# A change to a kernel

A Trainium2 kernel in raw Bass. Each change is traced through the code before it is run; then its result is given, and at the end why.

## The inputs

From the reference program:

~~~python
D_MODEL = 1024
BATCH = 1
SEQ = 256
DEPTH = 2
MEM_LEN = 256
SB_HEADS = 8
SB_HEAD_DIM = 64
SB_WIDTH = SB_HEADS * SB_HEAD_DIM
SB_BLOCK = 128
GDN_HEADS = 4
GDN_HEAD_DIM = 128
GDN_WIDTH = GDN_HEADS * GDN_HEAD_DIM
GDN_CHUNK = 64
CONV_WIDTH = 4
MIX_WIDTH = SB_WIDTH + GDN_WIDTH
OFF_SB = 3 * SB_WIDTH
OFF_GQKV = OFF_SB + 3 * GDN_WIDTH
OFF_GZ = OFF_GQKV + GDN_WIDTH
OFF_GA = OFF_GZ + GDN_HEADS
N_IN = OFF_GA + GDN_HEADS
XATTN_HEADS = 4
XATTN_HEAD_DIM = D_MODEL // XATTN_HEADS
D_FF = 2816
RMS_EPS = 1e-6
L2_EPS = 1e-6
F32 = jnp.float32
HEAD_DIM = 64
ROPE_DIM = HEAD_DIM // 4
ROPE_THETA = 500000.0
Q_BLOCK = 128
NEG_INF = -1e30
POS_BIG = 1e30
MOBA_HEADS = 6
MOBA_BLOCK = 256
MOBA_TOPK = 3
NSA_HEADS = 4
NSA_CMP_LEN = 32
NSA_CMP_STRIDE = 16
NSA_CMP_HIDDEN = 4 * HEAD_DIM
NSA_SLC_BLOCK = 64
NSA_SLC_TOPN = 16
NSA_WINDOW = 512
FOX_HEADS = 6
N_BRANCH = 3
MOBA_W = MOBA_HEADS * HEAD_DIM
NSA_W = NSA_HEADS * HEAD_DIM
FOX_W = FOX_HEADS * HEAD_DIM
def setup_inputs(seed=0):
    out = dict(first_inputs(seed))
    for name, value in second_inputs(seed + 1).items():
        if name != "x":
            out[name + "_2"] = value
    return out
def setup_inputs(seed=0):
    import zlib
    import numpy as np
    out = dict(_drawn_inputs(seed))
    spreads = {}
    factors = {'ffn1_norm': 4.082,
     'sb_out_norm': 3.547,
     'gdn_out_norm': 5.709,
     'xattn_norm': 8.0,
     'mem_norm': 8.0,
     'ffn2_norm': 6.21,
     'norm_g_2': 6.303,
     'b_gate_2': 8.0,
     'moba_qk_g_2': 8.0,
     'nsa_q_g_2': 8.0,
     'nsa_k_g_2': 8.0,
     'fox_qk_g_2': 8.0,
     'cmp_pe_2': 4.578}
    for name, (base, spread) in spreads.items():
        noise = np.random.default_rng([zlib.crc32(name.encode()), seed]).standard_normal(out[name].shape)
        drawn = base * np.exp(spread * noise) if base else spread * noise
        out[name] = jnp.asarray(drawn.astype(out[name].dtype))
    for name, factor in factors.items():
        out[name] = (out[name] * factor).astype(out[name].dtype)
    return out
~~~

## The kernel

This version passes the check below. Parts that the changes do not touch are left out, as marked.

~~~python
from contextlib import ExitStack, contextmanager
import numpy as np
import concourse.bass as bass
from concourse import mybir
F32 = mybir.dt.float32
F32R = mybir.dt.float32r
ALU = mybir.AluOpType
AF = mybir.ActivationFunctionType
AX = mybir.AxisListType.X
P = 128
T = 256
D = 1024
KD = D // P
LAYERS = 2
FF = 2816
KF = FF // P
EPS = 1e-6
BLOCKS = 16
SLAB = BLOCKS * P
RING = 5
ENC_SLABS, DEC_SLABS = 100, 40
ENC_ROUNDS, DEC_ROUNDS = ENC_SLABS // RING, DEC_SLABS // RING
SLABS = LAYERS * (ENC_SLABS + DEC_SLABS)
SB_HEADS, GH = 8, 4
XH = 4
LEVELS = 7
NH = 4
NCMP = (T - 32) // 16 + 1
TRI = 3 * P
BIG = 1e30
HEAD_LEN, BODY = 7, 5
BODIES = (KF - HEAD_LEN) // BODY
HALF = BLOCKS // 2
HALVES, AHEAD = 5, 3
FFN_SLABS = 3 * KF * KD // BLOCKS
assert BODY == RING and 2 * BODY % HALVES == 0 and HALF == KD and RING == HALVES
PAIRS, ROPED = 8, 5
class Columns:
    def __init__(self, **widths):
        self.at, n = {}, 0
        for name, w in widths.items():
            self.at[name] = (n, n + w)
            n += w
        self.n = n
    def __call__(self, table, name):
        a, b = self.at[name]
        return table[:, a:b]
CONST = Columns(ones=P, eps=1, pad=7, ident=P, bones=P, le=P, ge=P, level=LEVELS * P, rot=P, sbm=TRI, sbn=TRI, causal=TRI,
                cmpn=2 * NCMP, cmpm=2 * NCMP, cos=T, sin=T, final=KD)
FIRST = P + 8
ENC = Columns(g_ffn1=KD, g_mix=KD, g_x=KD, g_mem=KD, g_ffn2=KD, conv=48, g_sb=4, g_gdn=1, alog=GH, dt=GH, wab=KD * 8)
DEC = Columns(g_n=KD, wgf=KD * 18, bgate=24, qkg=2 * PAIRS, pe=32, w2k=256, w2v=128, kcg=1, bf=6)
SHARED = dict(x_hi="qk", w_hi="m_sq", w_lo="m_n", x_lo="za", part_used="v_full",
# ... lines 54 to 59 left out
    def __init__(self, old=None):
        self.old, self.now = old, {}
    def total(self, path, sig):
        return self.old.now.get((path, sig), 0)
    def before(self, path, sig):
        return self.old.now.get((path, sig, "before"), 0)
class Worker:
    def __init__(self, eng, name, sems, counts):
        self.e, self.name, self.sems, self.c = eng, name, sems, counts
        self.stack = [(("all",), None)]
        self.done, self.waited, self.names = [{}], [{}], [{}]
        self.last = None
    @contextmanager
    def scope(self, name, times=None):
        k = self.names[-1].get(name, 0)
        self.names[-1][name] = k + 1
        path = self.stack[-1][0] + (f"{name}{k}",)
        for sig, n in self.done[-1].items():
            self.c.now[(path, sig, "before")] = n
        for level in (self.names, self.done, self.waited):
            level.append({})
        if times is None:
            self.stack.append((path, None))
            yield None
        else:
            with self.e.Fori(0, times) as i:
                self.stack.append((path, i))
                yield i
        self.stack.pop()
        self.waited.pop()
        self.names.pop()
        inner = self.done.pop()
        for sig, n in inner.items():
            self.c.now[(path, sig)] = n
            self.done[-1][sig] = self.done[-1].get(sig, 0) + n * (times or 1)
        if self.last:
            self.last = (self.last[0], len(self.stack), self.done[-1].get(self.last[0], 0))
    def wait(self, sig, k=0):
        sig = SHARED.get(sig, sig)
        if k <= self.waited[-1].get(sig, -99):
            return
        self.waited[-1][sig] = k
        if not self.c.old:
            return
        v = k
        for path, _ in self.stack[1:]:
            v += self.c.before(path, sig)
        fixed = v
        for path, reg in self.stack[1:]:
            if reg is not None and self.c.total(path, sig):
                v = reg * self.c.total(path, sig) + v
        if isinstance(v, int) and v == 0:
            return
        assert fixed >= 0, (self.name, sig, k, self.stack[-1][0])
        self.e.wait_ge(self.sems(sig), v)
    def tell(self, ins, sig=None):
        sig = SHARED.get(sig, sig) or self.name + "_step"
        ins.then_inc(self.sems(sig), 1)
        self.done[-1][sig] = self.done[-1].get(sig, 0) + 1
        self.last = (sig, len(self.stack), self.done[-1][sig])
    def own(self):
        sig, depth, n = self.last
        self.wait(sig, n if depth == len(self.stack) else 0)
def build_program(nc, counts, arrays, out):
    with ExitStack() as ctx:
        def sb(name, *shape):
            return ctx.enter_context(nc.sbuf_tensor(name, [P, *shape], F32))
        made = {}
        def sems(name):
            if name not in made:
                made[name] = ctx.enter_context(nc.semaphore(name))
            return made[name]
        bank = [ctx.enter_context(nc.psum_tensor(f"bank{i}", [P, 512], F32)) for i in range(8)]
# ... lines 133 to 136 left out
        sq = sb("sq", KD, T)
        rstd = sb("rstd", T)
        enc_par, dec_par = sb("enc_par", LAYERS, ENC.n), sb("dec_par", LAYERS, DEC.n)
        epar, dpar = sb("epar", ENC.n), sb("dpar", DEC.n)
        def C(name):
            return CONST(const, name)
        def tiles(ap, n):
            return ap.rearrange("p (a b) -> p a b", a=n)
        def repeat(ap, n):
            return ap.unsqueeze(1).broadcast_to([ap.shape[0], n, ap.shape[1]])
        def spread(ap, n):
            return ap.unsqueeze(2).broadcast_to([ap.shape[0], ap.shape[1], n])
        ident, ones, bones, le = C("ident"), C("ones"), C("bones"), C("le")
# ... lines 150 to 153 left out
        def take(*shape):
            n = int(np.prod(shape))
            v = arena[:, at[0]:at[0] + n]
            at[0] += n
            assert at[0] <= room, (at, room)
            if len(shape) == 2:
                return v.rearrange("p (a b) -> p a b", a=shape[0])
            if len(shape) == 3:
                return v.rearrange("p (a b c) -> p a b c", a=shape[0], b=shape[1])
            return v
        def parts(name, n):
            n0 = at[0] + -(arena_at // 4 + at[0]) % 8
            at[0] = n0 + 2 * n
            assert at[0] <= room, (at, room)
            return [nc.alloc_sbuf_tensor_at(f"{name}_{s}", [P, n], F32R, offset=arena_at + 4 * (n0 + i * n))
                    for i, s in enumerate(("hi", "lo"))]
# ... lines 170 to 219 left out
            def __init__(self, w, base):
                self.w, self.base, self.n, self.loop, self.first = w, base, 0, None, False
                self.start = self.told = 0
            def block(self, wide=1):
                slab, pos = divmod(self.n, BLOCKS)
                assert pos + wide <= BLOCKS
                if pos == 0:
                    rnd = self.base + slab // RING
                    if self.loop is not None:
                        rnd = rnd + self.loop
                    self.w.e.wait_ge(sems(f"slab_ready{slab % RING}"), rnd * 16 + 16)
                    self.first = True
                self.n += wide
                return ring[:, slab % RING, pos * P:(pos + wide) * P]
        def block_parts(w):
            half, pos = divmod(w.n - w.start, HALF)
            w.first = w.first or w.n % BLOCKS == 0
            w.n += 1
            c = (half % HALVES * HALF + pos) * P
            return [x[:, c:c + P] for x in w_parts] + [pos == 0, half + 1 - w.told]
        def mm(pe, out_, lhsT, rhs, start=True, stop=True, tell=None, stream=None):
            ins = nc.tensor.matmul(out_, lhsT, rhs, start=start, stop=stop, skip_group_check=True)
            if stream is not None and stream.first:
                assert tell is None
                pe.tell(ins, "slab_used")
                stream.first = False
            elif tell:
                pe.tell(ins, tell)
        def transpose(pe, out_, in_, tell=None):
            n = in_.shape[0]
            ins = nc.tensor.transpose(out_, in_, ident[0:n, 0:n])
            if tell:
                pe.tell(ins, tell)
        def project(pe, w, rhs, nk, b, tell, each=None, half=2, part=None):
            for j in range(half) if part is None else (part,):
                for k in range(nk):
                    if each:
                        pe.wait(each, k + 1)
                    blk = w.block()
                    mm(pe, bank[b][:, j * T:(j + 1) * T], blk, rhs[:, k, :], k == 0, k == nk - 1,
                       tell if (j == half - 1 and k == nk - 1) else None, w)
        def project_split(pe, w, rhs, nk, b, tell, each=None):
            for j in range(2):
                o = bank[b][:, j * T:(j + 1) * T]
                for k in range(nk):
# ... lines 265 to 269 left out
                    x_hi, x_lo = (x[:, k * T:(k + 1) * T] for x in rhs)
                    mm(pe, o, w_hi, x_hi, k == 0, False, None, w)
                    mm(pe, o, w_hi, x_lo, False, False, "part_used" if fresh else None)
                    mm(pe, o, w_lo, x_hi, False, k == nk - 1, tell if (j == 1 and k == nk - 1) else None)
        def project_tokens(pe, w, lhs, b, wide, lo, tell, each=None, ks=range(KD)):
            for k in ks:
                if each:
                    pe.wait(each, k + 1)
                blk = w.block(wide)
                for t in range(2):
                    mm(pe, bank[b + t][:, lo:lo + wide * P], lhs[:, k, t * P:(t + 1) * P], blk, k == 0, k == KD - 1,
                       tell if k == KD - 1 else None, w)
        def act(a, dst, src, func, tell=None, **kw):
            a.tell(nc.scalar.activation(dst, src, func, **kw), tell)
        def rsqrt(a, dst, src, scale, tell, after_ln=None):
            act(a, dst, src, AF.Ln, after_ln, bias=C("eps"), scale=scale)
            a.own()
            act(a, dst, dst, AF.Exp, tell, scale=-0.5)
        def tt(d, out_, a, b, op, tell=None):
            d.tell(d.e.tensor_tensor(out_, a, b, op), tell)
        def ts(d, out_, a, s1, op0, s2=None, op1=None, tell=None):
            if op1 is None:
                d.tell(d.e.tensor_scalar(out_, a, s1, None, op0), tell)
            else:
                d.tell(d.e.tensor_scalar(out_, a, s1, s2, op0, op1), tell)
        def stt(d, out_, a, s, b, op0, op1, tell=None):
            d.tell(nc.vector.scalar_tensor_tensor(out=out_, in0=a, scalar=s, in1=b, op0=op0, op1=op1), tell)
        def sigmoid_tail(d, e, tell=None):
            ts(d, e, e, 1.0, ALU.add)
            d.own()
            d.tell(nc.vector.reciprocal(e, e), tell)
            d.own()
        def norm_pe(pe):
            for k in range(KD):
                pe.wait("x_sq", k // 2 + 1)
                mm(pe, bank[7][:, 0:T], ones, sq[:, k, :], k == 0, k == KD - 1, "x_sum" if k == KD - 1 else None)
        def norm_act(a, between=lambda: None):
            a.wait("h", 0)
            for j in range(4):
                act(a, sq[:, 2 * j:2 * j + 2, :], h[:, 2 * j:2 * j + 2, :], AF.Square, "x_sq")
            between()
            a.wait("x_sum", 1)
            rsqrt(a, rstd[:, :], bank[7][:, 0:T], 1.0 / D, "x_rstd")
        def norm_dve(d, gain, dst, tell="x_n"):
            d.wait("x_rstd", 1)
            for k in range(KD):
                stt(d, dst[:, k, :], h[:, k, :], gain[:, k:k + 1], rstd[:, :], ALU.mult, ALU.mult, tell)
        def add_residual(d, banks, scale, full):
            for j, b in enumerate(banks):
                d.wait(full, j + 1)
                hj = h[:, 2 * j:2 * j + 2, :]
                stt(d, hj, tiles(bank[b][:, :], 2), scale, hj, ALU.mult, ALU.add, "h")
        block = ctx.enter_context(nc.Block())
        @block.sync
        def _(e):
            sp = Worker(e, "sp", sems, counts)
            for dst, src in ((h[:, :, :], arrays["x"]), (const[:, 0:FIRST], arrays["const"][:, 0:FIRST]),
                             (enc_par[:, :, :], arrays["enc"])):
                e.dma_start(dst, src).then_inc(sems("loaded"), 16)
            for s in range(RING):
                e.dma_start(ring[:, s, :], arrays["w"][s]).then_inc(sems(f"slab_ready{s}"), 16)
            for dst, src in ((const[:, FIRST:], arrays["const"][:, FIRST:]), (memT, arrays["mem"]),
                             (dec_par[:, :, :], arrays["dec"])):
                e.dma_start(dst, src).then_inc(sems("loaded_rest"), 16)
            with e.Fori(1, SLABS // RING) as r:
                for s in range(RING):
                    e.wait_ge(sems("slab_used"), r * RING + (s - RING + 2))
                    e.dma_start(ring[:, s, :], arrays["w"][r * RING + s]).then_inc(sems(f"slab_ready{s}"), 16)
            sp.wait("h", 1 + LAYERS * 16 + KD + LAYERS * 4)
            e.dma_start(out, h[:, :, :]).then_inc(sems("stored"), 16)
            e.wait_ge(sems("stored"), 16)
        def ffn_pe(pe, w):
            with pe.scope("ffn"):
                norm_pe(pe)
                w.start = w.n
                for f in range(HEAD_LEN):
                    if f >= 5:
                        pe.wait("ff", f - 4)
                    project_split(pe, w, x_parts, KD, f % 5, "gu_full", "x_lo" if f == 0 else None)
                with pe.scope("body", BODIES):
                    w.told = 2 * HEAD_LEN + AHEAD
                    for f in range(BODY):
                        pe.wait("ff", f - 3)
                        project_split(pe, w, x_parts, KD, (HEAD_LEN + f) % 5, "gu_full")
                w.told = 0
                w.n = w.start + KF * BLOCKS
                for b in (5, 6, 7, 0):
                    project_split(pe, w, a_parts, KF, b, "down_full", "ff" if b == 5 else None)
        def mixer_pe(pe, w):
            with pe.scope("mix"):
# ... lines 360 to 369 left out
                for k in range(KD):
                    pe.wait("m_sq", k // 2 + 1)
                    mm(pe, bank[7][:, 0:T], ones, sq[:, k, :], k == 0, k == KD - 1, "m_sum" if k == KD - 1 else None)
                def scores(i):
                    b, o = 2 + i % 2, (i % 2) * 64
                    q, k = qT[o:o + 64, i // 2, :], kT[o:o + 64, i // 2, :]
                    pe.wait("qk", 4)
                    if i >= 2:
                        pe.wait("z_sb", i - 1)
                    mm(pe, bank[b][:, 0:T], k[:, 0:P], q)
                    mm(pe, bank[b][:, T:TRI], k[:, P:T], q[:, P:T], tell="z_full")
                def sums(i):
                    b, s = 4 + i % 2, spm[:, i % 2, :]
                    pe.wait("v_sb", 2)
                    pe.wait("sp_sb", i + 1)
                    if i >= 2:
                        pe.wait("c_out", i - 1)
                    mm(pe, bank[b][:, 0:T], C("ge"), s[:, 0:T], stop=False)
                    mm(pe, bank[b][:, P:T], ones, s[:, T:TRI], start=False)
                    mm(pe, bank[b][:, T:TRI], C("ge"), s[:, T:TRI], tell="c_full")
                def values(i):
                    b, o, a = 6 + (i // 2) % 2, (i % 2) * 64, am[:, i % 2, :]
                    pe.wait("ab", 1)
                    pe.wait("m_rstd", 1)
                    pe.wait("a_sb", i + 1)
                    if i >= 4 and i % 2 == 0:
                        pe.wait("o_out", i // 2 - 1)
                    mm(pe, bank[b][o:o + 64, 0:T], vS[:, 0, i * 64:i * 64 + 64], a[:, 0:T], stop=False)
                    mm(pe, bank[b][o:o + 64, P:T], vS[:, 1, i * 64:i * 64 + 64], a[:, T:TRI], start=False,
                       tell="o_full" if i % 2 else "o_half")
# ... lines 400 to 414 left out
                def filler(n=1):
                    for _ in range(n):
                        if not left:
                            return
                        j = left.pop(0)
                        if j < 8:
                            if j in (0, 2):
                                pe.wait("g_out", 7 + j // 2)
                            elif j % 2 == 0:
                                pe.wait("f_out", j // 2 - 1)
                            project(pe, w, memn, KD, j // 2 % 2, "f_full", "m_n", part=j % 2)
                        else:
                            g, k = divmod(j - 8, KD)
                            pe.wait("f_out", 4 + 2 * g)
                            project_tokens(pe, w, memn, 0, 4, 0, "f_full", ks=(k,))
# ... lines 430 to 472 left out
                def cut(a, i):
                    return a[:, i * P:(i + 1) * P]
                def four(b, c, lhs, rhs, tell):
                    for i in range(GH):
                        mm(pe, cut(bank[b], i), cut(lhs, c * GH + i), cut(rhs, c * GH + i), tell=tell if i == GH - 1 else None)
# ... lines 478 to 510 left out
                for i in range(GH):
                    b, o = 6 + i // 2, (i % 2) * T
                    mm(pe, bank[b][:, o:o + P], cut(vn[:, 0, :], i), qkd[:, i, :])
                    mm(pe, bank[b][:, o + P:o + T], ss[:, i, :], qg[:, i, :], stop=False)
                    mm(pe, bank[b][:, o + P:o + T], cut(vn[:, 1, :], i), qkd[:, GH + i, :], start=False,
                       tell="go_full" if i % 2 else None)
                for j in range(2):
                    pe.wait("go_sq", j + 1)
                    mm(pe, bank[2 + j][:, :], ones, sq[:, 2 * j:2 * j + 2, :], tell="gs_full")
                filler(24)
                pe.wait("mixed", 6)
                for b in (4, 5, 0, 1):
                    if b == 0:
                        pe.wait("f_out", 8)
                    project(pe, w, mix, KD, b, "w_full")
        def cross_pe(pe, w):
            with pe.scope("cross"):
# ... lines 528 to 548 left out
                                          px[:, j % 2, t * T + m * P:t * T + (m + 1) * P],
                                          "t_full" if t == 1 and m == 1 else None)
                    if i >= 2:
                        j = i - 2
                        pe.wait("pt", j + 1)
                        if j:
                            pe.wait("xo", j)
                        for d in range(2):
                            for m in range(2):
                                mm(pe, bank[7][:, d * T:(d + 1) * T], vx[:, m, j * T + d * P:j * T + (d + 1) * P],
                                   ptx[:, j % 2, m * T:(m + 1) * T], m == 0, m == 1, "o_full" if d == 1 and m == 1 else None)
                pe.wait("xo", XH)
                for b in range(4):
                    project(pe, w, xo, KD, b, "w_full")
        def hybrid_pe(pe, w):
            with pe.scope("hybrid"):
                norm_pe(pe)
                for i in range(PAIRS + 2):
                    if i < PAIRS:
                        if i >= 2:
                            pe.wait("q_sq", i - 1)
                        project(pe, w, xn, KD, i % 2, "qk_full", "x_n")
                    if 1 <= i <= PAIRS:
                        pe.wait("q_sq", i)
                        if i >= 3:
# ... lines 574 to 608 left out
                def filler(n=2):
                    for _ in range(n):
                        if not left:
                            return
                        j, s = divmod(left.pop(0), 2)
                        if s == 0:
                            if j < 2:
                                pe.wait("z_out", 3 + j)
                            else:
                                pe.wait("gl_e", 2 * (j - 1))
                        project(pe, w, xn, KD, j % 2, "gl_full", part=s)
# ... lines 620 to 649 left out
                def scores(i):
                    kind, q, k, o, o2 = UNITS[i][:5]
                    b = 2 + i % 2
                    if i >= 2:
                        pe.wait("s_out", i - 1)
                    Q, K = qn[o:o + 64, q, :], qn[o:o + 64, k, :]
                    mm(pe, bank[b][:, 0:P], Q[:, 0:P], K[:, 0:P])
                    mm(pe, bank[b][:, P:TRI], Q[:, P:T], K, tell="s_full")
                def forget_rows(i):
                    j = i - FOX0
                    pe.wait("fm", j + 1)
                    if j:
                        pe.wait("nmf", j)
                    pe.wait("kcs_ln", 1)
                    mm(pe, bank[5][:, 0:T], ones, fm[:, j % 2, 0:T], stop=False)
                    mm(pe, bank[5][:, P:T], ones, fm[:, j % 2, T:TRI], start=False, tell="row_full")
                def turn(i):
                    pe.wait("pn", 2 * i + 2)
                    if i:
                        pe.wait("pt", i)
                    p = p2[:, i % 2, :]
                    transpose(pe, bank[4][:, 0:P], p[:, 0:P])
                    transpose(pe, bank[4][:, P:T], p[:, P:T])
                    transpose(pe, bank[4][:, T:TRI], p[:, T:TRI], "t_full")
# ... lines 674 to 716 left out
                for b in (6, 7, 0, 1):
                    project(pe, w, mg, KD, b, "w_full")
        @block.tensor
        def _(e):
            pe = Worker(e, "pe", sems, counts)
            e.wait_ge(sems("loaded"), 48)
            with pe.scope("encoder", LAYERS) as l:
                w = Stream(pe, l * ENC_ROUNDS)
                ffn_pe(pe, w)
                mixer_pe(pe, w)
                cross_pe(pe, w)
                ffn_pe(pe, w)
                assert w.n == ENC_SLABS * BLOCKS, w.n
            with pe.scope("final"):
                norm_pe(pe)
            with pe.scope("decoder", LAYERS) as l:
                w = Stream(pe, l * DEC_ROUNDS + LAYERS * ENC_ROUNDS)
                hybrid_pe(pe, w)
                assert w.n == DEC_SLABS * BLOCKS, w.n
        def ffn_act(a, rnd, slab0):
            def high(u, rnd, told=0):
                slab, c = slab0 + u // 2, u % HALVES * HALF * P
                if u % 2 == 0:
                    a.e.wait_ge(sems(f"slab_ready{slab % RING}"), (rnd + slab // RING) * 16 + 16)
                if u >= HALVES:
                    a.wait("part_used", u - HALVES + 2 - told)
                act(a, w_parts[0][:, c:c + HALF * P], ring[:, slab % RING, u % 2 * HALF * P:(u % 2 + 1) * HALF * P],
                    AF.Copy, "w_hi")
            def silu(f, k):
                a.wait("gu_full", k)
                act(a, ebuf[:, f % 5, :], bank[f % 5][:, 0:T], AF.Silu, "ff_e")
            with a.scope("ffn"):
                norm_act(a, lambda: [high(u, rnd) for u in range(AHEAD)])
                for k in range(KD):
                    a.wait("x_n", k + 1)
                    act(a, x_parts[0][:, k * T:(k + 1) * T], xn[:, k, :], AF.Copy, "x_hi")
                for f in range(HEAD_LEN):
                    if f:
                        silu(f - 1, f)
                    for u in range(2 * f + AHEAD, 2 * f + AHEAD + 2):
                        high(u, rnd)
                with a.scope("body", BODIES) as i:
                    for f in range(HEAD_LEN, HEAD_LEN + BODY):
                        silu(f - 1, f - HEAD_LEN)
                        for u in range(2 * f + AHEAD, 2 * f + AHEAD + 2):
                            high(u, i + rnd, 2 * HEAD_LEN)
                silu(KF - 1, KF)
                for u in range(2 * KF + AHEAD, 3 * KF):
                    high(u, rnd)
        def mixer_act(a):
            with a.scope("mix"):
                a.e.wait_ge(sems("loaded_rest"), 48)
                norm_act(a)
                for j in range(4):
                    a.wait("qk_full", j + 1)
                    act(a, (qT if j < 2 else kT)[:, 2 * (j % 2):2 * (j % 2) + 2, :], tiles(bank[j][:, :], 2), AF.Copy, tell="qk")
                for j in range(4):
                    act(a, sq[:, 2 * j:2 * j + 2, :], memT[:, 2 * j:2 * j + 2, :], AF.Square, "m_sq")
                for t in range(2):
                    a.wait("v_full", t + 1)
# ... lines 777 to 780 left out
                a.wait("x_n", KD)
                rsqrt(a, rstd[:, :], bank[7][:, 0:T], 1.0 / D, "m_rstd")
                a.wait("za", 2)
                act(a, zl, za, AF.Abs)
# ... lines 785 to 791 left out
                def head(i):
                    b, u = 2 + i % 2, i % 2
                    a.wait("z_full", i + 1)
                    if i >= 2:
                        a.wait("c_out", i - 1)
                    act(a, sa[:, u, :], bank[b][:, 0:TRI], AF.Abs, scale=0.125)
                    act(a, zs[:, u, :], bank[b][:, 0:TRI], AF.Copy, "z_sb", scale=0.125)
                    a.own()
                    act(a, sa[:, u, :], sa[:, u, :], AF.Exp, scale=-1.0)
                    a.own()
                    act(a, sl[:, u, :], sa[:, u, :], AF.Ln, "l_sb", bias=1.0)
                def weights(i):
                    a.wait("d_sb", i + 1)
                    if i >= 2:
                        a.wait("o_full" if i % 2 else "o_half", (i - 2) // 2 + 1)
                    act(a, am[:, i % 2, :], sl[:, i % 2, :], AF.Exp, "a_sb")
                def output(j):
                    a.wait("o_full", j + 1)
                    act(a, yo[:, j, :], bank[6 + j % 2][:, 0:T], AF.Copy, "o_out")
# ... lines 811 to 820 left out
                            act(a, raw[:, 2 * i:2 * i + 2, 3:T + 3], src, AF.Copy, "g_out")
                        else:
                            act(a, zT[:, 2 * (i - 6):2 * (i - 6) + 2, :], src, AF.Copy, "g_out")
                    if i >= 4 and i % 2 == 0:
                        output((i - 4) // 2)
                a.own()
                for j in range(2):
                    act(a, sq[:, 2 * j:2 * j + 2, :], yo[:, 2 * j:2 * j + 2, :], AF.Square, "o_sq")
                for j in range(3):
                    a.wait("y", 2 * j + 2)
                    act(a, yc[:, 4 * j:4 * j + 4, :], yc[:, 4 * j:4 * j + 4, :], AF.Silu, "ys")
                act(a, zT, zT, AF.Silu, "gz_e")
                for j in range(2):
                    a.wait("os_full", j + 1)
                    rsqrt(a, rs[:, 2 * j:2 * j + 2, :], tiles(bank[4 + j][:, :], 2), 1.0 / 64, "os_rstd", "os_out")
                left = list(range(8))
                def filler(n=1):
                    for _ in range(n):
                        if not left:
                            return
                        j = left.pop(0)
                        a.wait("f_full", j + 1)
                        if j < 4:
                            act(a, kx[:, 2 * j:2 * j + 2, :], tiles(bank[j % 2][:, :], 2), AF.Copy, "f_out")
                        else:
                            g = (j - 4) // 2
                            act(a, vx[:, j % 2, g * 512:(g + 1) * 512], bank[j % 2][:, :], AF.Copy, "f_out")
                def squares(j):
                    act(a, sq[:, 4 * j:4 * j + 4, :], yc[:, 4 * j:4 * j + 4, :], AF.Square, "l_sq")
                for j in range(2):
                    squares(j)
# ... lines 852 to 855 left out
                for j in range(4):
                    a.wait("l_full", j + 1)
                    rsqrt(a, sq[:, 2 * j:2 * j + 2, :], tiles(bank[7 - j % 2][:, :], 2), 1.0, "l_rstd", "l_ln")
                filler(2)
                for lv in range(LEVELS):
# ... lines 861 to 870 left out
                act(a, vn[:, 1, :], bank[5][:, :], AF.Copy, "vn")
                a.wait("mixed", 4)
                for j in range(2):
                    a.wait("go_full", j + 1)
                    act(a, yo[:, 2 * j:2 * j + 2, :], tiles(bank[6 + j][:, :], 2), AF.Copy)
                    act(a, sq[:, 2 * j:2 * j + 2, :], tiles(bank[6 + j][:, :], 2), AF.Square, "go_sq")
                for j in range(2):
                    a.wait("gs_full", j + 1)
                    rsqrt(a, rs[:, 2 * j:2 * j + 2, :], tiles(bank[2 + j][:, :], 2), 1.0 / P, "gs_rstd")
                filler(8)
        def cross_act(a):
            with a.scope("cross"):
                norm_act(a)
                def query(i):
                    a.wait("q_full", i + 1)
                    act(a, qx[:, 2 * i:2 * i + 2, :], tiles(bank[i][:, :], 2), AF.Copy, "q")
                query(0)
                for i in range(XH + 2):
                    if i + 1 < XH:
                        query(i + 1)
                    if i < XH:
                        a.wait("mx", i + 1)
                        if i >= 2:
                            a.wait("t_full", i - 1)
                        for t in range(2):
                            act(a, px[:, i % 2, t * T:(t + 1) * T], bank[4 + i % 2][:, t * T:(t + 1) * T], AF.Exp, "p",
                                bias=nm[:, i % 2, t:t + 1], scale=1.0 / 16, accum_out=sm[:, i % 2, t:t + 1])
                    if 1 <= i <= XH:
                        a.wait("t_full", i)
                        if i >= 3:
                            a.wait("o_full", i - 2)
                        act(a, ptx[:, (i - 1) % 2, :], bank[6][:, :], AF.Copy, "pt")
                    if i >= 2:
                        j = i - 2
                        a.wait("o_full", j + 1)
                        act(a, xo[:, 2 * j:2 * j + 2, :], tiles(bank[7][:, :], 2), AF.Copy, "xo")
        def hybrid_act(a):
            with a.scope("hybrid"):
                norm_act(a)
                for i in range(PAIRS + 1):
                    if i < PAIRS:
# ... lines 912 to 918 left out
                    if i >= 1:
                        j = i - 1
                        a.wait("qs_full", j + 1)
                        rsqrt(a, rs2[:, j % 2, :], bank[2 + j % 2][:, :], 1.0 / 64, "q_rstd", "q_ln")
                a.wait("kv_full", 1)
                act(a, kvc, bank[6][:, 0:T], AF.Copy, "kvc")
# ... lines 925 to 936 left out
                act(a, ft, xf, AF.Abs)
                a.own()
                act(a, ft, ft, AF.Exp, scale=-1.0)
                a.own()
                act(a, ft, ft, AF.Ln, "ft", bias=1.0)
                for j in range(4):
                    a.wait("z_full", j + 1)
                    u = j % 2
                    act(a, zb[:, 2 * j:2 * j + 2, :], tiles(bank[u][:, :], 2), AF.Silu, "z_out")
                for kv in range(2):
                    a.wait("hid_full", kv + 1)
                    act(a, hid[:, 2 * kv:2 * kv + 2, :], tiles(bank[5 + kv][:, 0:2 * NCMP], 2), AF.Silu, "hid_e")
                left = list(range(12))
                def filler(n=1):
                    for _ in range(n):
                        if not left:
                            return
                        j = left.pop(0)
                        a.wait("gl_full", j + 1)
                        for s in range(2):
                            act(a, gts[:, 2 * j + s, :], bank[j % 2][:, s * T:(s + 1) * T], AF.Identity, "gl_e",
                                bias=DEC(dpar, "bgate")[:, 2 * j + s:2 * j + s + 1])
                filler()
                a.wait("kc_full", 1)
                act(a, kcr, bank[2][:, 0:NCMP], AF.Copy)
# ... lines 962 to 967 left out
                a.wait("kcs_full", 1)
                rsqrt(a, kcs, bank[5][:, 0:NCMP], 1.0 / 64, "kcs_rstd", "kcs_ln")
                filler()
                a.wait("pc_d", 1)
# ... lines 972 to 997 left out
        def used_pt(i):
            mine = "o_full" if UNITS[i][7] and UNITS[i][3] else "o_part"
            same = [j for j in range(i + 1) if ("o_full" if UNITS[j][7] and UNITS[j][3] else "o_part") == mine]
            return mine, len(same)
        @block.scalar
        def _(e):
            a = Worker(e, "act", sems, counts)
            e.wait_ge(sems("loaded"), 48)
            with a.scope("encoder", LAYERS) as l:
                ffn_act(a, l * ENC_ROUNDS, 0)
                mixer_act(a)
                cross_act(a)
                ffn_act(a, l * ENC_ROUNDS, ENC_SLABS - FFN_SLABS)
            with a.scope("final"):
                norm_act(a)
            with a.scope("decoder", LAYERS):
                hybrid_act(a)
        def ffn_dve(d, gain, slab0):
            def low(u, told=0):
                slab, c = slab0 + u // 2, u % HALVES * HALF * P
                d.wait("w_hi", u + 1 - told)
                tt(d, w_parts[1][:, c:c + HALF * P], ring[:, slab % RING, u % 2 * HALF * P:(u % 2 + 1) * HALF * P],
                   w_parts[0][:, c:c + HALF * P].bitcast(F32), ALU.subtract, "w_lo")
            def silu_mul(f, at0, k):
                d.wait("ff_e", k)
                e, x_hi, x_lo = ebuf[:, f % 5, :], a_parts[0][:, bass.ds(at0, T)], a_parts[1][:, bass.ds(at0, T)]
                tt(d, e, e, bank[f % 5][:, T:2 * T], ALU.mult)
                d.own()
                d.tell(nc.vector.tensor_copy(x_hi, e))
                d.own()
                tt(d, x_lo, e, x_hi.bitcast(F32), ALU.subtract, "ff")
            with d.scope("ffn"):
                d.wait("h", 0)
                for u in range(AHEAD):
                    low(u)
                d.wait("x_rstd", 1)
                for k in range(KD + 2):
                    if k < KD:
                        stt(d, xn[:, k, :], h[:, k, :], gain[:, k:k + 1], rstd[:, :], ALU.mult, ALU.mult, "x_n")
                    if k >= 2:
                        c = (k - 2) * T
                        d.wait("x_hi", k - 1)
                        tt(d, x_parts[1][:, c:c + T], xn[:, k - 2, :], x_parts[0][:, c:c + T].bitcast(F32),
                           ALU.subtract, "x_lo")
                for f in range(HEAD_LEN):
# ... lines 1043 to 1052 left out
                for u in range(2 * KF + AHEAD, 3 * KF):
                    low(u)
                add_residual(d, (5, 6, 7, 0), 0.5, "down_full")
        def mixer_dve(d):
            with d.scope("mix"):
# ... lines 1058 to 1063 left out
                for k in range(KD):
                    stt(d, memn[:, k, :], memT[:, k, :], ENC(epar, "g_mem")[:, k:k + 1], rstd[:, :], ALU.mult, ALU.mult, "m_n")
                d.wait("zl", 1)
                stt(d, zl, za, 0.0, zl, ALU.max, ALU.add)
# ... lines 1068 to 1072 left out
                d.own()
                d.tell(nc.vector.reciprocal(bt, bt), "gg")
                def softplus(i):
                    u = i % 2
                    d.wait("l_sb", i + 1)
                    stt(d, spm[:, u, :], zs[:, u, :], 0.0, sl[:, u, :], ALU.max, ALU.add)
                    d.own()
                    tt(d, spm[:, u, :], spm[:, u, :], C("sbm"), ALU.mult, "sp_sb")
                def exponent(i):
                    u = i % 2
                    d.wait("c_full", i + 1)
                    tt(d, sl[:, u, :], zs[:, u, :], bank[4 + u][:, 0:TRI], ALU.subtract, "c_out")
                    d.own()
                    stt(d, sl[:, u, :], sl[:, u, :], 0.0, C("sbn"), ALU.min, ALU.add, "d_sb")
                conv = ENC(epar, "conv")
                def convolve(j):
                    d.wait("g_out", j + 1)
                    for c in (2 * j, 2 * j + 1):
                        ts(d, yc[:, c, :], raw[:, c, 0:T], conv[:, 4 * c:4 * c + 1], ALU.mult)
                    for k in range(1, 4):
                        for c in (2 * j, 2 * j + 1):
                            d.own()
                            stt(d, yc[:, c, :], raw[:, c, k:T + k], conv[:, 4 * c + k:4 * c + k + 1], yc[:, c, :],
                                ALU.mult, ALU.add, "y" if (k == 3 and c % 2) else None)
# ... lines 1097 to 1156 left out
                for j in range(2):
# ... lines 1158 to 1162 left out
                    tt(d, mix[:, 4 + 2 * j:6 + 2 * j, :], y, zT[:, 2 * j:2 * j + 2, :], ALU.mult, "mixed")
                add_residual(d, (4, 5, 0, 1), 1.0, "w_full")
        def cross_dve(d):
            with d.scope("cross"):
                norm_dve(d, ENC(epar, "g_x"), xn)
                for i in range(XH + 1):
                    if i < XH:
                        u = i % 2
                        d.wait("s_full", i + 1)
                        d.tell(nc.vector.reduce_max(mx[:, u, 0:2], tiles(bank[4 + u][:, :], 2), AX))
                        d.own()
                        ts(d, nm[:, u, 0:2], mx[:, u, 0:2], -1.0 / 16, ALU.mult, tell="mx")
                    if i >= 1:
                        j, u = i - 1, (i - 1) % 2
                        d.wait("p", 2 * j + 2)
                        d.tell(nc.vector.reciprocal(sm[:, u, 2:4], sm[:, u, 0:2]))
                        d.own()
                        for t in range(2):
                            p = px[:, u, t * T:(t + 1) * T]
                            ts(d, p, p, sm[:, u, 2 + t:3 + t], ALU.mult, tell="pn")
                add_residual(d, (0, 1, 2, 3), 1.0, "w_full")
        def hybrid_dve(d):
            with d.scope("hybrid"):
                norm_dve(d, DEC(dpar, "g_n"), xn)
                gain = DEC(dpar, "qkg")
                for i in range(PAIRS + 1):
                    if i < PAIRS:
                        d.wait("q_rstd", i + 1)
                        for s in range(2):
                            stt(d, qn[:, 2 * i + s, :], raw2[:, i % 2, s * T:(s + 1) * T], gain[:, 2 * i + s:2 * i + s + 1],
                                rs2[:, i % 2, s * T:(s + 1) * T], ALU.mult, ALU.mult, "qn")
                    if 1 <= i <= ROPED:
                        j, u = i - 1, (i - 1) % 2
# ... lines 1196 to 1229 left out
                d.own()
                d.tell(nc.vector.reduce_max(mc, pc, AX))
                d.own()
                tt(d, pc, pc, mc.unsqueeze(2).broadcast_to([P, 2 * NH, NCMP]), ALU.subtract, "pc_d")
                d.wait("pc_e", 1)
                d.tell(nc.vector.reduce_sum(smc, pc, AX))
                d.own()
                d.tell(nc.vector.reciprocal(smc, smc))
                tt(d, p4, p4, repeat(C("cmpm"), NH), ALU.mult)
                d.own()
# ... lines 1240 to 1243 left out
                for i in range(n + 3):
                    if i < n:
# ... lines 1246 to 1258 left out
                        d.own()
                        d.tell(nc.vector.reduce_max(mx2[:, u, 0:1], s2[:, u, 0:P], AX))
                        d.tell(nc.vector.reduce_max(mx2[:, u, 1:2], s2[:, u, P:TRI], AX))
                        d.own()
                        ts(d, nm2[:, u, :], mx2[:, u, :], -1.0, ALU.mult, tell="nm")
                    if 1 <= i <= n:
                        j, u = i - 1, (i - 1) % 2
                        d.wait("p", j + 1)
                        d.tell(nc.vector.reciprocal(rc2[:, u, :], sm2[:, u, :]))
                        d.own()
                        if UNITS[j][0] == "nsa":
# ... lines 1270 to 1280 left out
                for br in range(3):
                    for j in range(4):
# ... lines 1283 to 1286 left out
                        g, o = gts[:, 8 * br + 2 * j:8 * br + 2 * j + 2, :], mg[:, 2 * j:2 * j + 2, :]
                        if br == 0:
                            tt(d, o, y, g, ALU.mult, "up_out")
                        else:
                            tt(d, g, y, g, ALU.mult, "up_out")
                            d.own()
                            tt(d, o, o, g, ALU.add, "merged" if br == 2 else None)
                add_residual(d, (6, 7, 0, 1), 1.0, "w_full")
        @block.vector
        def _(e):
            d = Worker(e, "dve", sems, counts)
            e.wait_ge(sems("loaded"), 48)
            d.tell(nc.vector.memset(rstd[:, 0:1], 0.0), "h")
            with d.scope("encoder", LAYERS) as l:
                d.tell(nc.vector.tensor_copy(epar[:, :], enc_par[:, l, :]), "par")
                d.own()
                ffn_dve(d, ENC(epar, "g_ffn1"), 0)
                mixer_dve(d)
                cross_dve(d)
                ffn_dve(d, ENC(epar, "g_ffn2"), ENC_SLABS - FFN_SLABS)
            with d.scope("final"):
                norm_dve(d, C("final"), h, "h")
            with d.scope("decoder", LAYERS) as l:
                d.tell(nc.vector.tensor_copy(dpar[:, :], dec_par[:, l, :]), "par")
                d.own()
                hybrid_dve(d)
        @block.gpsimd
        def _(e):
            g = Worker(e, "pool", sems, counts)
            e.wait_ge(sems("loaded"), 48)
            with g.scope("encoder", LAYERS):
                with g.scope("ffn"):
                    pass
                with g.scope("mix"):
                    g.e.wait_ge(sems("loaded_rest"), 48)
                    g.wait("x_n", KD)
                    tt(g, raw[:, :, 0:3], tiles(ident[:, 0:36], 12), tiles(ident[:, 0:36], 12), ALU.subtract, "raw0")
                    g.wait("gg", 1)
                    tt(g, gm, repeat(le, 8), spread(gg, P), ALU.mult, "gm")
                    tt(g, bm, repeat(ident, 8), spread(bt, P), ALU.mult, "bm")
                    g.wait("y", 6)
                    for x in (xx, xt):
                        tt(g, tiles(x, 8), repeat(ident, 8), repeat(ones, 8), ALU.mult, "start")
                    g.wait("lt", 2)
                    for lv in range(LEVELS):
                        if lv >= 2:
                            g.wait("y_full", 2 * (lv - 1))
                        m = C("level")[:, lv * P:(lv + 1) * P]
                        tt(g, tiles(ct[:, lv % 2, :], 8), lt, repeat(m, 8), ALU.mult, "ct")
                with g.scope("cross"):
                    pass
                with g.scope("ffn"):
                    pass
            with g.scope("final"):
                pass
            with g.scope("decoder", LAYERS):
                with g.scope("hybrid"):
                    g.wait("lf", 1)
                    for j in range(6):
                        u = j % 2
                        if j >= 2:
                            g.wait("row_full", j - 1)
                        cols = [lf[:, t, j:j + 1].broadcast_to([P, P]) for t in range(2)]
                        tt(g, fm[:, u, 0:P], le, cols[0], ALU.mult)
                        tt(g, fm[:, u, P:T], ones, cols[0], ALU.mult)
                        tt(g, fm[:, u, T:TRI], le, cols[1], ALU.mult, "fm")
FOX0 = 14
UNITS = ([("moba", j // 2, 3 + j // 2, (j % 2) * 64, 64 * j, j // 2, True, True) for j in range(6)]
         + [u for j in range(NH) for u in (
             ("nsa", 6 + j // 2, 8, (j % 2) * 64, 384, 3 + j // 2, True, False),
             ("nsa", 6 + j // 2, 9, (j % 2) * 64, 448, 3 + j // 2, False, True))]
         + [("fox", 10 + j // 2, 13 + j // 2, (j % 2) * 64, 64 * j, 5 + j // 2, True, True) for j in range(6)])
UNITS_HEAD = {6 + 2 * j + s: j for j in range(NH) for s in range(2)}
# ... lines 1360 to 1362 left out
    def put(name, v):
        a, b = CONST.at[name]
        c[:, a:b] = np.asarray(v, f).reshape(P, b - a)
# ... lines 1366 to 1405 left out
def per_feature(v):
    return np.asarray(v).reshape(-1, P).T
def pack(cols, **parts):
    return np.concatenate([np.asarray(parts[n]).reshape(P, b - a) for n, (a, b) in cols.at.items()], 1)
def by_tile(w):
    k, n = w.shape
    return w.reshape(k // P, P, n // P, P).transpose(2, 0, 1, 3).reshape(-1, P, P)
def by_row(w):
    k, n = w.shape
    return w.reshape(k // P, P, n // P, P).transpose(0, 2, 1, 3).reshape(-1, P, P)
def gate_up(w):
    return np.concatenate([by_tile(w[:, :FF]).reshape(KF, KD, P, P), by_tile(w[:, FF:]).reshape(KF, KD, P, P)],
                          1).reshape(-1, P, P)
def encoder_blocks(i, l):
    w, kv = i["w_in"][l], i["xattn_w_kv"][l]
    return [gate_up(i["ffn1_w_in"][l]), by_tile(i["ffn1_w_out"][l]),
            by_tile(w[:, 0:1024]), by_row(w[:, 1024:1536]), by_tile(w[:, 1536:3584]),
            by_tile(kv[:, 0:D]), by_row(kv[:, D:D + 512]), by_row(kv[:, D + 512:]),
            by_tile(i["w_out"][l]), by_tile(i["xattn_w_q"][l]), by_tile(i["xattn_w_o"][l]),
            gate_up(i["ffn2_w_in"][l]), by_tile(i["ffn2_w_out"][l])]
SPLITS = dict(mq=384, mk=384, mv=384, mz=384, nq=256, kc=64, vc=64, ksl=64, vsl=64, kw=64, vw=64, ng=12, nz=256,
              fq=384, fk=384, fv=384, ff=6, fz=384, gl=3072)
def columns(w):
    out, n = {}, 0
    for name, width in SPLITS.items():
        out[name] = w[:, n:n + width]
        n += width
    return out
def hybrid_blocks(i, l):
    c = columns(i["w_in_2"][l])
    cat = lambda *names: np.concatenate([c[n] for n in names], 1)
    w1 = i["cmp_w1_2"][l].reshape(2, 32, 64, 2, P).transpose(3, 1, 0, 2, 4).reshape(64, P, P)
    return [by_tile(cat("mq", "mk", "nq", "ksl", "ksl", "kw", "kw", "fq", "fk", "kc", "vc")),
            by_row(cat("mv", "vsl", "vw")), by_row(c["fv"][:, 0:256]), by_row(c["fv"][:, 256:384]),
            by_tile(cat("mz", "nz", "fz")), w1, by_tile(c["gl"]), by_tile(i["w_up_moba_2"][l]),
            by_tile(i["w_up_nsa_2"][l]), by_tile(i["w_up_fox_2"][l]), by_tile(i["w_out_2"][l])]
# ... lines 1442 to 1469 left out
def kernel(**inputs):
# ... lines 1471 to 1474 left out
    for _ in range(2):
        nc = bacc.Bacc("TRN2", target_bir_lowering=False, num_devices=1)
        aps = {n: nc.dram_tensor(f"in_{n}", a.shape, F32, kind="ExternalInput").ap() for n, a in arrays.items()}
        out = nc.dram_tensor("out", (P, KD, T), F32, kind="ExternalOutput").ap()
# ... lines 1479 to 1484 left out
~~~

## The check

Each version is built for the chip and then run in the instruction-level simulator with its race detector on. The run must end, and the outputs must be finite and agree with the reference within bounds. A version can fail by a data race, a semaphore race, a deadlock, NaN or inf, wrong values, a read of memory that it has not written, or a refusal by the build. The simulator fills memory that was never written with NaN and refuses most reads of bytes that still belong to an earlier tile.

## Change 1, to the kernel above

~~~diff
--- before.py
+++ after.py
@@ -302,14 +302,16 @@
         def norm_pe(pe):
             for k in range(KD):
                 pe.wait("x_sq", k // 2 + 1)
-                mm(pe, bank[7][:, 0:T], ones, sq[:, k, :], k == 0, k == KD - 1, "x_sum" if k == KD - 1 else None)
-        def norm_act(a, between=lambda: None):
-            a.wait("h", 0)
+                mm(pe, bank[3][:, 0:T], ones, sq[:, k, :], k == 0, k == KD - 1, "x_sum" if k == KD - 1 else None)
+        def norm_act(a, between=lambda: None, load=True):
             for j in range(4):
+                a.wait("h", j - 3)
                 act(a, sq[:, 2 * j:2 * j + 2, :], h[:, 2 * j:2 * j + 2, :], AF.Square, "x_sq")
+            if load:
+                nc.scalar.preload_act_table_set("natural_log_exp_and_others")
             between()
             a.wait("x_sum", 1)
-            rsqrt(a, rstd[:, :], bank[7][:, 0:T], 1.0 / D, "x_rstd")
+            rsqrt(a, rstd[:, :], bank[3][:, 0:T], 1.0 / D, "x_rstd")
         def norm_dve(d, gain, dst, tell="x_n"):
             d.wait("x_rstd", 1)
             for k in range(KD):
@@ -335,7 +337,7 @@
                 for s in range(RING):
                     e.wait_ge(sems("slab_used"), r * RING + (s - RING + 2))
                     e.dma_start(ring[:, s, :], arrays["w"][r * RING + s]).then_inc(sems(f"slab_ready{s}"), 16)
-            sp.wait("h", 1 + LAYERS * 16 + KD + LAYERS * 4)
+            sp.wait("h", 4 + LAYERS * 16 + KD + LAYERS * 4)
             e.dma_start(out, h[:, :, :]).then_inc(sems("stored"), 16)
             e.wait_ge(sems("stored"), 16)
         def ffn_pe(pe, w):
@@ -558,7 +560,7 @@
                                 mm(pe, bank[7][:, d * T:(d + 1) * T], vx[:, m, j * T + d * P:j * T + (d + 1) * P],
                                    ptx[:, j % 2, m * T:(m + 1) * T], m == 0, m == 1, "o_full" if d == 1 and m == 1 else None)
                 pe.wait("xo", XH)
-                for b in range(4):
+                for b in (0, 1, 2, 7):
                     project(pe, w, xo, KD, b, "w_full")
         def hybrid_pe(pe, w):
             with pe.scope("hybrid"):
@@ -750,6 +752,7 @@
                 for k in range(KD):
                     a.wait("x_n", k + 1)
                     act(a, x_parts[0][:, k * T:(k + 1) * T], xn[:, k, :], AF.Copy, "x_hi")
+                nc.scalar.preload_act_table_set("silu_and_others")
                 for f in range(HEAD_LEN):
                     if f:
                         silu(f - 1, f)
@@ -830,6 +833,7 @@
                     a.wait("y", 2 * j + 2)
                     act(a, yc[:, 4 * j:4 * j + 4, :], yc[:, 4 * j:4 * j + 4, :], AF.Silu, "ys")
                 act(a, zT, zT, AF.Silu, "gz_e")
+                nc.scalar.preload_act_table_set("natural_log_exp_and_others")
                 for j in range(2):
                     a.wait("os_full", j + 1)
                     rsqrt(a, rs[:, 2 * j:2 * j + 2, :], tiles(bank[4 + j][:, :], 2), 1.0 / 64, "os_rstd", "os_out")
@@ -880,7 +884,7 @@
                 filler(8)
         def cross_act(a):
             with a.scope("cross"):
-                norm_act(a)
+                norm_act(a, load=False)
                 def query(i):
                     a.wait("q_full", i + 1)
                     act(a, qx[:, 2 * i:2 * i + 2, :], tiles(bank[i][:, :], 2), AF.Copy, "q")
@@ -946,6 +950,7 @@
                 for kv in range(2):
                     a.wait("hid_full", kv + 1)
                     act(a, hid[:, 2 * kv:2 * kv + 2, :], tiles(bank[5 + kv][:, 0:2 * NCMP], 2), AF.Silu, "hid_e")
+                nc.scalar.preload_act_table_set("natural_log_exp_and_others")
                 left = list(range(12))
                 def filler(n=1):
                     for _ in range(n):
@@ -1027,7 +1032,7 @@
                 d.own()
                 tt(d, x_lo, e, x_hi.bitcast(F32), ALU.subtract, "ff")
             with d.scope("ffn"):
-                d.wait("h", 0)
+                d.own()
                 for u in range(AHEAD):
                     low(u)
                 d.wait("x_rstd", 1)
@@ -1180,7 +1185,7 @@
                         for t in range(2):
                             p = px[:, u, t * T:(t + 1) * T]
                             ts(d, p, p, sm[:, u, 2 + t:3 + t], ALU.mult, tell="pn")
-                add_residual(d, (0, 1, 2, 3), 1.0, "w_full")
+                add_residual(d, (0, 1, 2, 7), 1.0, "w_full")
         def hybrid_dve(d):
             with d.scope("hybrid"):
                 norm_dve(d, DEC(dpar, "g_n"), xn)
@@ -1296,7 +1301,8 @@
         def _(e):
             d = Worker(e, "dve", sems, counts)
             e.wait_ge(sems("loaded"), 48)
-            d.tell(nc.vector.memset(rstd[:, 0:1], 0.0), "h")
+            for c in range(4):
+                d.tell(nc.vector.memset(rstd[:, c:c + 1], 0.0), "h")
             with d.scope("encoder", LAYERS) as l:
                 d.tell(nc.vector.tensor_copy(epar[:, :], enc_par[:, l, :]), "par")
                 d.own()
~~~

### Trace

1. The diff, in order.
- `norm_pe`: the sum of squares goes to `bank[3][:, 0:T]` instead of bank 7.
- `norm_act`: one `a.wait("h", 0)` becomes `a.wait("h", j - 3)` before each Square. A table preload is added under `load`, and `rsqrt` reads bank 3.
- `sp.wait`: constant 1 becomes 4.
- `cross_pe` and `add_residual` in `cross_dve`: banks (0,1,2,3) become (0,1,2,7).
- `ffn_act`, `mixer_act`, `hybrid_act`: one preload each. `cross_act` uses `load=False`.
- `ffn_dve`: `d.wait("h", 0)` becomes `d.own()`.
- Vector block: four memsets of `rstd` columns 0..3, each telling `h`.

2. Count of `h`. The tells are 4 memsets, 4 residuals of 4 in each of 2 encoder layers (32), 8 from the final `norm_dve`, and 4 in each of 2 decoder layers (8). The sum is 52. The output wait is 4 + 32 + 8 + 8 = 52. The store therefore waits for the very last residual write.

3. What value does `a.wait("h", j - 3)` produce? `wait` adds `before` along the stack, and `reg * total` for loops.
- Encoder layer 0, first ffn: 4 before the encoder, 0 before ffn0, so the values are 1, 2, 3, 4. `fixed` is 1 at least, so the assertion holds. This explains the four memsets.
- Layer 1, first ffn: 17, 18, 19, 20. Layer 0 ended at 20, and its last residual raised the count to 17, 18, 19, 20. Value 17 means `h[:, 0:2]` is written, 18 means `h[:, 2:4]`, and so on, matching the slice that each Square reads.
- Mix, layer 0: 8 tells have happened, waits are 5..8. Same match.
- Final: before is 36, waits 33..36, the last residual again.
- The cache test `k <= self.waited[-1].get(sig, -99)` lets -3, -2, -1, 0 through in turn.

4. Decoder layer 0 follows `norm_dve(d, C("final"), h, "h")`, which tells once per k, eight times, not four. Before the decoder the count is 44. The waits are 41..44. At 41 five k slices are written (k = 0..4), and Square 0 reads 0,1. At 42 there are six, and it reads 2,3. At 43 there are seven, and it reads 4,5. At 44 all eight, and it reads 6,7. Each read is covered. Layer 1 waits 45..48, the residual's own four.

5. Does the PE write of bank 3 meet a reader? `norm_pe` can now start after `x_sq` 1, that is after the first residual tell, while VectorE still reads the other residual banks.
- After ffn the residual banks are (5,6,7,0). Bank 3 was last a gate bank with f = 18. VectorE's `silu_mul` on it precedes the down projection's residual on its own queue, and ScalarE's `silu` precedes the norm's Squares on its own.
- After mix: (4,5,0,1). Bank 3 was last read by ScalarE's `gs_rstd` rsqrt of `bank[2 + j]`, which precedes its Squares.
- After cross: (0,1,2,7). Bank 3 held query 3, copied by ScalarE in `query(3)` before the norm.
- After hybrid: (6,7,0,1). Scores used banks 2 and 3; VectorE's reading precedes its residual. Part of the up-projection lines is left out.
- Final to decoder: the final `rsqrt` read of bank 3 precedes the decoder's `x_sq`.

No residual tuple has 3. The Trainium skill on PSUM says that two engines on one bank and quadrant at once collide. Had cross kept bank 3, its fourth residual read would have met the norm; the swap to 7 removes that.

6. Is bank 7 free for cross's last projection? It held the head outputs; `pe.wait("xo", XH)` stands before the projections, and ScalarE tells `xo` on copying from `bank[7]`. Both the PE list and the `add_residual` list say (0,1,2,7), so tile pairs 0..3 line up. The next writer of bank 7 is the second ffn's down projection, behind `x_lo` and `ff` of VectorE, which follow the residual read.

7. Bank 7 for `m_sum` in mix was formerly behind the norm. Now its former reader is the ffn residual j = 2. `norm_act` ends with `h` at its full value before ScalarE reaches any `m_sq`, and PE waits `m_sq`. Bank 3 as a qk bank in mix, and as query 3 in cross, is behind `x_n`, which follows `x_rstd`, hence the read of bank 3.

8. Does the early write to `sq` overtake a reader? In mix PE reads `sq` for `gs`, and ScalarE has waited `gs_full`. VectorE's reads of the l2 scales in `sq` precede its first residual tell. In ffn and cross the only reader shown is the norm's own matmul, closed by `x_sum`. `sq` is its own tensor, outside the arena. While PE still reads `a_parts`, `mix`, `xo` or `mg`, only `sq` is written; the names taken in the left-out lines are not visible, so an alias of one of these to `sq` cannot be excluded or asserted. `between()`, which writes `w_parts`, comes after the j = 3 wait, as late as before.

9. `rstd`: ScalarE's Ln writes it after `h` 4, hence after all four memsets. The norms' later writes follow VectorE's earlier reads through the full `h` count; the `m_rstd` write in mix follows them through `a.wait("x_n", KD)`.

10. `d.own()` in `ffn_dve`. For the first ffn, `last` is `("par", 2, 1)` and the stack has length 3, so the wait is `par` with k = 0: before(ffn0) = 1 plus l × 1, giving 1 then 2. Each is raised by the `epar` copy of that trip, so there is no hang. For the second ffn, scope exit rewrote `last` to `h` at depth 2, so k = 0 gives the old wait. In the first case the lost `h` wait mattered only for VectorE's own writes; the `par` copy stands behind them on the same strict FIFO, and its completion was awaited. VectorE reads `h` only after `x_rstd`, which follows the full `h` wait on ScalarE.

11. Could the earlier start form a cycle? ScalarE waits `h`, VectorE waits `w_full` or `down_full`, and PE issues those before `norm_pe`. No edge goes back.

12. Preloads. A load changes the active set, and an ACTIVATE with a missing function would give garbage. The Trainium skill on ScalarE says a compiler pass puts a load before every activation that needs one, and that Copy-like cheap functions are in every set. Ln and Exp share `natural_log_exp_and_others`. The skill does not list `silu_and_others`, nor the preload call; whether the builder knows both is an open point that printed code cannot settle.

13. Weighing: no fault was found. The riskiest new access is PE's norm write to bank 3 beside the unfinished residual, closed by the tuple `(0, 1, 2, 7)` and the other tuples lacking 3. The residual doubt is the builder's acceptance of the set name and hidden aliases of `sq`. The forecast is that the version passes.

Verdict before the run: it passes the check (chance of passing: 85 in 100).

### Result

The version passed the check.

## Why change 1 passed

A near version failed with a data race:

~~~text
PsumBankConflict: PSUM bank conflict (core 0): PE WRITE(bank7) and the earlier DVE READ(bank7) both use PSUM bank 7, partitions 0-31, and nothing orders them: the earlier instruction is DVE instruction #156 and engine PE is only synchronized with DVE instructions through #154.
[cut]
~~~

From that version to this one:

~~~diff
--- before.py
+++ after.py
@@ -303,5 +303,5 @@
             for k in range(KD):
                 pe.wait("x_sq", k // 2 + 1)
-                mm(pe, bank[7][:, 0:T], ones, sq[:, k, :], k == 0, k == KD - 1, "x_sum" if k == KD - 1 else None)
+                mm(pe, bank[3][:, 0:T], ones, sq[:, k, :], k == 0, k == KD - 1, "x_sum" if k == KD - 1 else None)
         def norm_act(a, between=lambda: None, load=True):
             for j in range(4):
@@ -312,5 +312,5 @@
             between()
             a.wait("x_sum", 1)
-            rsqrt(a, rstd[:, :], bank[7][:, 0:T], 1.0 / D, "x_rstd")
+            rsqrt(a, rstd[:, :], bank[3][:, 0:T], 1.0 / D, "x_rstd")
         def norm_dve(d, gain, dst, tell="x_n"):
             d.wait("x_rstd", 1)
@@ -561,5 +561,5 @@
                                    ptx[:, j % 2, m * T:(m + 1) * T], m == 0, m == 1, "o_full" if d == 1 and m == 1 else None)
                 pe.wait("xo", XH)
-                for b in range(4):
+                for b in (0, 1, 2, 7):
                     project(pe, w, xo, KD, b, "w_full")
         def hybrid_pe(pe, w):
@@ -1186,5 +1186,5 @@
                             p = px[:, u, t * T:(t + 1) * T]
                             ts(d, p, p, sm[:, u, 2 + t:3 + t], ALU.mult, tell="pn")
-                add_residual(d, (0, 1, 2, 3), 1.0, "w_full")
+                add_residual(d, (0, 1, 2, 7), 1.0, "w_full")
         def hybrid_dve(d):
             with d.scope("hybrid"):
~~~

The risky place is the sum of squares that now overlaps a residual. `a.wait("h", j - 3)` lets ScalarE square the first two slices after the first residual tell. `norm_pe` needs only `pe.wait("x_sq", k // 2 + 1)` before it writes, so VectorE may still be reading the later residual banks.

The near version put that sum in `bank[7]`, while the ffn residual runs over `(5, 6, 7, 0)`. Its message shows PE ordered through DVE #154 but writing bank 7 against the read of #156. That fits banks 5, 6 and 7 at j = 0, 1, 2, so the pair is likely the ffn residual and the following norm; the message does not name the lines. The hybrid tuple `(6, 7, 0, 1)` has the same weakness before decoder layer 1's norm.

This version writes `bank[3]`. The residual tuples are `(5, 6, 7, 0)`, `(4, 5, 0, 1)`, `(0, 1, 2, 7)` and `(6, 7, 0, 1)`, none with 3. Moving the norm alone would have left cross's old `(0, 1, 2, 3)` exposed at j = 3, hence the swap to 7 in both `cross_pe` and `cross_dve`; that mix is not run.

The deciding rule, that two engines need an order on one bank and quadrant, comes from the message and agrees with the Trainium skill's PSUM page.

The trace in hindsight. The forecast was right. Step 5 decided it: the norm can start after the first residual tell, and no residual tuple holds bank 3. Step 6 closed the new use of bank 7 in cross. The recount agrees: 4 + 32 + 8 + 8 = 52 tells of `h`; layer 1's first norm waits 17 to 20; the decoder's first norm waits 41 to 44. Step 5 on the mix and hybrid users of bank 3, and step 8 on VectorE's reads of `sq`, rest partly on left-out lines. The result settles step 12's doubt about `silu_and_others` for this build, and shows that the checker found no alias of `sq` that races. It settles neither point for the chip.

To carry over. When a wait on a whole residual is split into waits on its parts, list the PSUM banks that the later parts still read, and check that the next stage's early write uses none of them at any call site.
